# A change to a kernel

A Trainium2 kernel in raw Bass. Each change is traced through the code before it is run; then its result is given, and at the end why.

## The inputs

From the reference program:

~~~python
D_MODEL = 1024
BATCH = 1
SEQ = 512
DEPTH = 2
GRID_W = 64
CTX_LEN = 256
EPS = 1e-6
RET_HEADS = 8
RET_DV = D_MODEL // RET_HEADS
RET_DK = RET_DV // 2
RET_CHUNK = 128
ROPE_BASE = 10000.0
CONF_WIDTH = D_MODEL // 2
CONF_TAPS = 31
HY_WIDTH = D_MODEL // 2
HY_ORDER = 2
HY_SHORT_TAPS = 3
HY_BANDS = 16
HY_EMB = 2 * HY_BANDS + 1
HY_HIDDEN = 64
HY_DECAY_SHORT_PCT = 0.3
HY_DECAY_LONG_PCT = 1.5
HY_DECAY_TARGET = 1e-2
PEER_HEADS = 8
PEER_NKEYS = 128
PEER_EXPERTS = PEER_NKEYS * PEER_NKEYS
PEER_DKEY = D_MODEL // PEER_HEADS
PEER_TOPK = 16
PEER_TOKEN_BLOCK = 128
N_BRANCH = 3
OFF_Q = 0
OFF_K = OFF_Q + RET_HEADS * RET_DK
OFF_V = OFF_K + RET_HEADS * RET_DK
OFF_G = OFF_V + RET_HEADS * RET_DV
OFF_CONF = OFF_G + RET_HEADS * RET_DV
OFF_HY = OFF_CONF + 2 * CONF_WIDTH
OFF_GATE = OFF_HY + (HY_ORDER + 1) * HY_WIDTH
IN_COLS = OFF_GATE + N_BRANCH * D_MODEL
kernel_name = "hybrid_retention_conformer_hyena_peer_dit"
~~~

The reference program's inputs, by name, type and shape:

~~~text
x: float32 [1, 512, 1024]
c: float32 [1, 1024]
ctx: float32 [1, 256, 1024]
c_ctx: float32 [1024]
ada_w: float32 [2, 1024, 6144]
ada_b: float32 [2, 6144]
norm1_g: float32 [2, 1024]
norm2_g: float32 [2, 1024]
w_in: float32 [2, 1024, 8704]
ret_decay_logit: float32 [2, 2, 8]
ret_gn_g: float32 [2, 1024]
w_br_ret: float32 [2, 1024, 1024]
conf_dw_w: float32 [2, 31, 512]
conf_dw_b: float32 [2, 512]
conf_ln_g: float32 [2, 512]
conf_ln_b: float32 [2, 512]
w_br_conf: float32 [2, 512, 1024]
hy_short_w: float32 [2, 3, 1536]
hy_short_b: float32 [2, 1536]
hy_w1: float32 [2, 33, 64]
hy_b1: float32 [2, 64]
hy_freq: float32 [2, 64]
hy_w2: float32 [2, 64, 64]
hy_b2: float32 [2, 64]
hy_w3: float32 [2, 64, 2048]
hy_b3: float32 [2, 2048]
hy_bias: float32 [2, 2, 512]
w_br_hy: float32 [2, 512, 1024]
w_out: float32 [2, 1024, 1024]
peer_wq: float32 [2, 1024, 1024]
peer_keys: float32 [2, 8, 2, 128, 64]
peer_u: float32 [2, 16384, 1024]
peer_v: float32 [2, 16384, 1024]
final_g: float32 [1024]
~~~

## The kernel

This version passes the check below. Parts that the changes do not touch are left out, as marked.

~~~python
import math
from contextlib import ExitStack
import numpy as np
import concourse.bass as bass
from concourse import mybir
F32 = mybir.dt.float32
U32 = mybir.dt.uint32
F32R = mybir.dt.float32r
ALU = mybir.AluOpType
ACT = mybir.ActivationFunctionType
AX = mybir.AxisListType
ds = bass.ds
P = 128
D = 1024
KC = D // P
SEQ, CTX = 512, 256
# ... lines 17 to 34 left out
NPAR = _at
class Count:
    def __init__(self, nc, stack, name):
        self.sem = stack.enter_context(nc.semaphore(name))
        self.base = 0
    def at(self, n):
        return n + self.base
    def add(self, n):
        self.base += n
def build(nc, xT, cT, ctxT, final_g, ada, mix, peer_u, peer_uv, peer_rows, peer_v, par, hw1, hw2, hw3, keys, k_mats, k_rope,
          k_dec, k_decc, k_feat_x, k_feat_c, k_win_x, k_win_c, k_dft_x, k_dft_c, out):
    stack = ExitStack()
    with stack:
        M0 = -(-(14208 + NPAR + 265) // 8) * 8
# ... lines 49 to 51 left out
        ps = stack.enter_context(nc.psum_tensor("psum", [P, 8, 512], F32))
# ... lines 53 to 59 left out
        loaded = [new(f"weights_loaded_{k}") for k in range(4)]
        blocks_done = new("blocks_done")
        bank_free = new("bank_free")
        gate_ready = new("gate_ready")
        consts_in = new("consts_loaded")
        store_done = new("store_done")
        pe_a, pe_b = new("pe_first"), new("pe_second")
        dve_a, dve_b, dve_c = new("dve_first"), new("dve_second"), new("dve_third")
        act_a, act_b = new("act_first"), new("act_second")
# ... lines 69 to 73 left out
        block_hi, block_lo = new("block_rounded"), new("block_split")
        w_ready = new("w_split")
        rows_out, columns_done = new("ada_rows_out"), new("ada_columns_done")
# ... lines 77 to 88 left out
        def area(at, *shape):
            n = int(np.prod(shape))
            v = flat(at, n)
            if len(shape) == 2:
                v = v.rearrange("p (a b) -> p a b", b=shape[1])
            if len(shape) == 3:
                v = v.rearrange("p (a b c) -> p a b c", b=shape[1], c=shape[2])
            return v
        T_OF = {"X": SEQ, "C": CTX}
# ... lines 98 to 101 left out
        ring = area(9216, 4, 1024)
        mats = area(13312, 7, 128)
        ident, rotate, mean_d, mean_c, mean_h, ones, iota = (mats[:, n, :] for n in range(7))
        pars = area(14208, NPAR)
# ... lines 106 to 108 left out
        cs = area(o + 128, 8, 2)
        cs_sig = area(o + 144, 8, 2)
# ... lines 111 to 118 left out
        runs = []
# ... lines 120 to 137 left out
        def load_ahead(eng, n):
            at, j = place[0] + 4, 0
            ahead = order[at:at + n]
            while j < len(ahead):
                kind, l, first = ahead[j]
# ... lines 143 to 145 left out
                if kind != "peer" and whole > 4:
                    with eng.Fori(0, whole // 4) as i:
                        for k in range(4):
                            eng.wait_ge(blocks_done.sem, blocks_done.at(4 * i + (j + k + 1)))
                            eng.dma_start(ring[:, k, :], tables[kind][l, ds(4 * i + (first + k), 1)].rearrange("o p n -> p (o n)"))\
                               .then_inc(loaded[k].sem, 16)
                else:
                    for k in range(whole):
                        eng.wait_ge(blocks_done.sem, blocks_done.at(j + k + 1))
                        eng.dma_start(ring[:, k, :], block_of(ahead[j + k])).then_inc(loaded[k].sem, 16)
                j += whole
        def streamed(n, products):
            place[0] += n
            blocks_done.add(n)
            bank_free.add(products)
            for k in range(4):
                loaded[k].add(16 * n // 4)
        def pe_linear(pe, first, n, act, T):
            with pe.Fori(0, n // 4) as i:
                for k in range(4):
                    pe.wait_ge(loaded[k].sem, loaded[k].at(16 * i + (4 * first + 16)))
                    pe.wait_ge(bank_free.sem, bank_free.at(4 * i + (first + k + 1)))
# ... lines 168 to 170 left out
                    last.then_inc(blocks_done.sem, 1)
        def split_tensor(name, at, *shape):
            return nc.alloc_sbuf_tensor_at(name, [P] + list(shape), F32R, offset=sb_at + 4 * at)
        ring_lo = split_tensor("ring_lo", 9216, 4, 1024)
        def pe_products(pe, out, lhs, rhs, first, last):
            for j, (x, y) in enumerate(((0, 0), (0, 1), (1, 0))):
                done = pe.matmul(out, lhs[x], rhs[y], start=first and j == 0, stop=last and j == 2)
            return done
        def act_round(act, x, hi):
            for kc in range(x.shape[1]):
                act.activation(hi[:, kc, :], x[:, kc, :], ACT.Copy).then_inc(act_a.sem, 1)
        def dve_rest(dve, x, hi, lo, n):
            for kc in range(x.shape[1]):
                dve.wait_ge(act_a.sem, act_a.at(n + kc + 1))
                last = dve.tensor_tensor(lo[:, kc, :], x[:, kc, :], hi[:, kc, :].bitcast(F32), ALU.subtract)
            last.then_inc(dve_a.sem, 1)
        def act_round_block(act, hi2, j, n, k):
            act.wait_ge(loaded[k % 4].sem, loaded[k % 4].at(4 * j + (16 * (k // 4) + 16)))
            act.wait_ge(blocks_done.sem, blocks_done.at(j + (k - 1)))
            act.activation(hi2[:, k % 2, :], ring[:, k % 4, :], ACT.Copy).then_inc(block_hi.sem, 1)
        def dve_rest_block(dve, hi2, n, k):
            dve.wait_ge(block_hi.sem, block_hi.at(n + (k + 1)))
            dve.tensor_tensor(ring_lo[:, k % 4, :], ring[:, k % 4, :], hi2[:, k % 2, :].bitcast(F32), ALU.subtract)\
               .then_inc(block_lo.sem, 1)
        def skewed(eng, n, prepare, finish, begun, more, unrolled=False):
# ... lines 196 to 202 left out
            elif n > 4:
                with eng.Fori(0, n // 4 - 1) as i:
# ... lines 205 to 211 left out
        def pe_split_linear(pe, hi2, first, n0, n, x, T):
            with pe.Fori(0, n // 4) as i:
                for k in range(4):
                    pe.wait_ge(block_lo.sem, block_lo.at(4 * i + (n0 + k + 1)))
                    pe.wait_ge(bank_free.sem, bank_free.at(4 * i + (first + k + 1)))
                    for kc in range(KC):
                        c = slice(kc * P, (kc + 1) * P)
# ... lines 219 to 224 stand in the diff
        ctx_h = area(M0 + 37008, D)
        ctx_out = area(8192, D)
        def gather_ctx(pool, table, bufs, first, end):
            for q in range(end - first):
                if q >= len(bufs):
                    pool.wait_ge(ctx_free.sem, ctx_free.at(q - len(bufs) + 1))
                pool.indirect_dma_start(bufs[q % len(bufs)], None, table,
                                        bass.IndirectOffsetOnAxis(ap=ctx_id[:, first + q:first + q + 1], axis=0))\
                    .then_inc(ctx_rows_in[q % len(bufs)].sem, 16)
        def ctx_dots(dve, bufs, first, end):
            for q in range(first, end):
# ... lines 236 to 239 left out
        def ctx_adds(dve, bufs, start, first, end):
            for q in range(first, end):
# ... lines 242 to 251 left out
        with nc.Block() as block:
            @block.sync
            def _(sp):
                for k in range(4):
                    sp.dma_start(ring[:, k, :], ada[0, k]).then_inc(loaded[k].sem, 16)
                sp.dma_start(res_flat["X"], xT).then_inc(consts_in.sem, 16)
                sp.dma_start(res_flat["C"], ctxT).then_inc(consts_in.sem, 16)
# ... lines 259 to 277 stand in the diff
        def pe_ada_block(pe, x, c, k):
            pe.wait_ge(loaded[k].sem, loaded[k].at(16 * x + (16 * c + 16)))
            for kc in range(KC):
                last = pe.matmul(ps[0:2, 5 + c, k * P:(k + 1) * P], cs[:, kc, :],
                                 ring[:, k, kc * P:(kc + 1) * P], start=kc == 0, stop=kc == KC - 1)
            last.then_inc(blocks_done.sem, 1)
        def pe_ada_columns(pe, x):
            for c in range(3):
                pe.wait_ge(rows_out.sem, rows_out.at(x + (c + 1)))
                for k in range(4):
                    last = pe.matmul(ada_columns[:, ds(8 * x + (8 * c + 2 * k), 2)],
                                     ada_rows[0:2, c, k * P:(k + 1) * P], ident[0:2, 0:2], start=True, stop=True)
                last.then_inc(columns_done.sem, 1)
        def pe_ada(pe, x):
            for c in range(3):
                for k in range(4):
                    pe_ada_block(pe, x, c, k)
            pe_ada_columns(pe, x)
        def act_ada_row(act, x, c):
            act.wait_ge(blocks_done.sem, blocks_done.at(4 * x + (4 * c + 4)))
            act.activation(ada_rows[0:2, c, :], ps[0:2, 5 + c, :], ACT.Copy).then_inc(rows_out.sem, 1)
        def act_ada(act, x):
            for c in range(3):
                act_ada_row(act, x, c)
        def dve_ada(dve):
            dve.wait_ge(columns_done.sem, columns_done.at(12))
            dve.tensor_copy(ada_raw, ada_columns)
        def counted_ada():
# ... lines 306 to 333 stand in the diff
                    act.activation(lt[:, 1, :], lt[:, 0, :], ACT.Exp).then_inc(act_a.sem, 1)
                @block.vector
# ... lines 336 to 342 stand in the diff
                    dve.wait_ge(act_a.sem, act_a.at(1))
                    dve.tensor_scalar(z2, y, 2.0, None, ALU.add)
                    dve.drain()
# ... lines 346 to 359 left out
                    b = par_of("ada_b").unsqueeze(2).broadcast_to([P, 48, 2])
                    dve.tensor_tensor(mod, ada_raw.rearrange("p (a b) -> p a b", b=2), b, ALU.add)
                    dve.drain()
                    for norm in range(2):
                        g = par_of("n1" if norm == 0 else "n2")
                        for s in range(2):
# ... lines 366 to 375 stand in the diff
            feat, h1, h2, rr = area(a, L), area(a + 512, L), area(a + 1024, L), area(a + 1536, L)
            w1, w2, w3 = area(a + 2048, HID), area(a + 2112, HID), area(a + 2176, 2048)
            a += 4224
# ... lines 379 to 389 left out
            k_feat, k_win, k_dft = (k_feat_x, k_win_x, k_dft_x) if s == "X" else (k_feat_c, k_win_c, k_dft_c)
# ... lines 391 to 394 left out
            with nc.Block() as block:
                @block.sync
                def _(sp):
                    sp.dma_start(feat[0:EMB, :], k_feat).then_inc(consts_in.sem, 16)
                    sp.dma_start(w1[0:EMB, :], hw1[l]).then_inc(consts_in.sem, 16)
                    sp.dma_start(w2[0:HID, :], hw2[l]).then_inc(consts_in.sem, 16)
# ... lines 401 to 406 stand in the diff
                                     stage[:, o].rearrange("p k r c -> p (k r c)")).then_inc(store_done.sem, 16)
                    sp.wait_ge(store_done.sem, store_done.at(32))
                @block.tensor
                def _(pe):
                    def energies(n):
                        for o in range(2):
                            for d in range(2):
                                pe.wait_ge(act_b.sem, act_b.at(4 * n + 2 * o + d + 1))
                                pe.matmul(ps[:, 4 + o, :], ones, sq[:, 2 * o + d, :], start=n == d == 0,
# ... lines 416 to 423 stand in the diff
                            j = 4 * n + q
                            if j >= 4:
# ... lines 426 to 431 stand in the diff
                    pe.wait_ge(gates_in[1].sem, gates_in[1].at(16))
                    j = 0
                    for o in range(2):
                        for kt in range(nt):
                            for r in range(2):
                                if j >= 4:
                                    pe.wait_ge(dve_b.sem, dve_b.at(j - 3))
                                for n in range(nt):
                                    last = pe.matmul(ps[:, j % 4, :], dft[:, n, r, kt * P:(kt + 1) * P],
# ... lines 441 to 453 stand in the diff
                                if n > 0:
                                    act.wait_ge(pe_b.sem, pe_b.at(4 * n + 2 * o + d - 3))
                                act.activation(sq[:, 2 * o + d, :], ab[:, n, d, o, :], ACT.Square).then_inc(act_b.sem, 1)
# ... lines 457 to 465 stand in the diff
                        hh, r = h[0:HID, :], rr[0:HID, :]
                        dve.tensor_scalar(hh, ps[0:HID, bank, 0:L], mlp[0:HID, col:col + 1], mlp[0:HID, 1:2], ALU.add, ALU.mult)
                        dve.drain()
# ... lines 469 to 473 left out
                        dve.drain()
                        dve.scalar_tensor_tensor(hh, r, -HI, hh, ALU.mult, ALU.add)
                        dve.drain()
# ... lines 477 to 484 stand in the diff
                                dve.wait_ge(pe_a.sem, pe_a.at(2 + j + 1))
                                dve.tensor_tensor(hb[:, d, :], ps[:, 2 * o + d, :], win[:, n, d, :], ALU.mult)\
                                   .then_inc(dve_a.sem, 1)
                            dve.drain()
                            dve.tensor_tensor(ab[:, n, 0, o, :], hb[:, 0, :], hb[:, 1, :], ALU.add)
                            last = dve.tensor_tensor(ab[:, n, 1, o, :], hb[:, 0, :], hb[:, 1, :], ALU.subtract)
# ... lines 491 to 499 left out
                    for o in range(2):
                        for kt in range(nt):
                            for r in range(2):
                                dve.wait_ge(pe_a.sem, pe_a.at(2 + 4 * nt + j + 1))
# ... lines 504 to 509 stand in the diff
            store_done.add(32)
            pe_a.add(2 + 4 * nt + 4 * nt)
            pe_b.add(4 * nt)
            act_a.add(2)
            act_b.add(4 * nt)
            dve_a.add(2 + 4 * nt)
# ... lines 516 to 521 stand in the diff
                @block.scalar
                def _(act):
                    for kc in range(KC):
                        act.activation(dst[:, kc, :], res[s][:, kc, :], ACT.Square).then_inc(act_a.sem, 1)
                    act.wait_ge(pe_a.sem, pe_a.at(1))
                    act.activation(rs, ps[:, 7, 0:T], ACT.Sqrt, bias=eps).then_inc(root_ready.sem, 1)
                    for kc in range(KC):
                        act.wait_ge(dve_a.sem, dve_a.at(kc + 1))
# ... lines 530 to 533 left out
                        else:
                            act.activation(dst[:, kc, :], dst[:, kc, :], ACT.Copy, scale=fin_g[:, kc:kc + 1])
                @block.tensor
                def _(pe):
                    for kc in range(KC):
                        pe.wait_ge(act_a.sem, act_a.at(kc + 1))
                        last = pe.matmul(ps[:, 7, 0:T], mean_d, dst[:, kc, :], start=kc == 0, stop=kc == KC - 1)
                    last.then_inc(pe_a.sem, 1)
                @block.vector
                def _(dve):
                    dve.wait_ge(root_ready.sem, root_ready.at(1))
                    dve.reciprocal(rs, rs)
                    dve.drain()
                    for kc in range(KC):
                        dve.tensor_tensor(dst[:, kc, :], res[s][:, kc, :], rs, ALU.mult).then_inc(dve_a.sem, 1)
# ... lines 549 to 551 left out
            dve_a.add(KC)
        def places(s):
            T = T_OF[s]
# ... lines 555 to 561 left out
            m["k_dft"] = k_dft_x if s == "X" else k_dft_c
# ... lines 563 to 576 left out
        both = {s: places(s) for s in ("C", "X")}
        def stage_project(s, m, full, beside=False):
# ... lines 579 to 586 left out
            with nc.Block() as block:
                @block.sync
                def _(sp):
                    if beside:
                        sp.dma_start(ctx_id, ctx_ids_d[1]).then_inc(ctx_in.sem, 16)
                        sp.dma_start(ctx_h, ctx_rows_d[1]).then_inc(ctx_in.sem, 16)
                    load_ahead(sp, total)
                if beside:
                    @block.gpsimd
                    def _(pool):
                        pool.wait_ge(ctx_in.sem, ctx_in.at(32))
                        gather_ctx(pool, peer_rows, bufs, 0, P)
                @block.tensor
                def _(pe):
                    pe.wait_ge(dve_a.sem, dve_a.at(1))
                    pe_split_linear(pe, hi2, 0, 0, n_qk, (u_hi, u_lo), T)
                    with pe.Fori(0, 2) as i:
                        for k in range(4):
                            pe.wait_ge(loaded[k].sem, loaded[k].at(16 * i + (4 * n_qk + 16)))
# ... lines 606 to 610 left out
                            last.then_inc(blocks_done.sem, 1)
# ... lines 612 to 614 left out
                def _(act):
                    def rounder(first, n0):
                        return lambda j, k: act_round_block(act, hi2, j + first, n0, k)
                    def sigmoid(first):
                        def finish(i, k):
                            act.wait_ge(blocks_done.sem, blocks_done.at(4 * i + (first + k + 1)))
                            act.wait_ge(bank_free.sem, bank_free.at(4 * i + (first + k + 1)))
# ... lines 622 to 633 left out
                def _(dve):
                    def rest(n0):
                        return lambda j, k: dve_rest_block(dve, hi2, j + n0, k)
                    def keep_qk(i, k):
                        dve.wait_ge(blocks_done.sem, blocks_done.at(4 * i + (k + 1)))
                        dve.tensor_copy(qk[:, ds(4 * T * i + (off + k) * T, T)], ps[:, k, 0:T]).then_inc(bank_free.sem, 1)
                    def keep_v(i, k):
                        dve.wait_ge(blocks_done.sem, blocks_done.at(4 * i + (n_qk + k + 1)))
# ... lines 642 to 662 left out
                    def keep_hp(i, k):
                        dve.wait_ge(blocks_done.sem, blocks_done.at(4 * i + (32 + k + 1)))
# ... lines 665 to 699 left out
        def stage_rope(m):
# ... lines 701 to 703 left out
            with nc.Block() as block:
                @block.sync
                def _(sp):
                    sp.dma_start(cos, k_rope[0]).then_inc(consts_in.sem, 16)
                    sp.dma_start(sin, k_rope[1]).then_inc(consts_in.sem, 16)
                @block.tensor
                def _(pe):
                    for n in range(8):
                        if n >= 2:
                            pe.wait_ge(dve_a.sem, dve_a.at(n - 1))
                        pe.matmul(ps[:, n % 2, :], rotate, qk[:, n * 512:(n + 1) * 512], start=True, stop=True)\
                          .then_inc(pe_a.sem, 1)
                @block.vector
                def _(dve):
                    dve.wait_ge(consts_in.sem, consts_in.at(32))
                    for n in range(8):
                        x = qk[:, n * 512:(n + 1) * 512]
                        dve.wait_ge(pe_a.sem, pe_a.at(n + 1))
                        dve.tensor_tensor(t[:, n % 2, :], ps[:, n % 2, :], sin, ALU.mult).then_inc(dve_a.sem, 1)
                        dve.tensor_tensor(x, x, cos, ALU.mult)
                        dve.drain()
                        dve.tensor_tensor(x, x, t[:, n % 2, :], ALU.add)
# ... lines 726 to 728 left out
        def stage_retention(s, m):
            T, nt = m["T"], m["nt"]
            own = [("own", j) for j in range(nt)]
            tiles = own + ([("ctx", j) for j in range(2)] if s == "X" else [])
# ... lines 733 to 764 left out
            with nc.Block() as block:
                @block.sync
                def _(sp):
                    sp.dma_start(lag, k_dec).then_inc(consts_in.sem, 16)
                    sp.dma_start(decc.rearrange("p a b -> p (a b)"), k_decc).then_inc(consts_in.sem, 16)
                @block.scalar
                def _(act):
# ... lines 772 to 785 left out
                    def step(x, c):
# ... lines 787 to 793 left out
                        act.activation(o_s, ps[:, 2 + 3 * (c % 2), 0:T], ACT.Copy).then_inc(act_b.sem, 1)
                    act.wait_ge(consts_in.sem, consts_in.at(32))
# ... lines 796 to 834 left out
                def _(dve):
# ... lines 836 to 847 left out
                    def centre(x, c):
                        dve.wait_ge(mean_ready.sem, mean_ready.at(x + (c + 1)))
                        dve.tensor_tensor(o_c, o_s, ps[:, 3, 0:T], ALU.subtract).then_inc(dve_b.sem, 1)
                    def end(x, c):
# ... lines 852 to 891 left out
                    dve.wait_ge(consts_in.sem, consts_in.at(32))
# ... lines 893 to 903 left out
        def stage_conformer(s, m):
# ... lines 905 to 917 left out
            with nc.Block() as block:
                @block.sync
                def _(sp):
                    sp.dma_start(m["fwd"].rearrange("p a b c -> p (a b c)"), m["k_dft"][0]).then_inc(consts_in.sem, 16)
                    load_ahead(sp, 16)
                @block.tensor
                def _(pe):
                    def merge_block(i, k):
                        pe.wait_ge(loaded[k].sem, loaded[k].at(16 * i + 16))
# ... lines 927 to 931 left out
                        last.then_inc(blocks_done.sem, 1)
# ... lines 933 to 941 left out
                    pe.wait_ge(dve_a.sem, dve_a.at(1))
# ... lines 943 to 948 left out
                def _(act):
                    def gate(i, k):
                        act.wait_ge(blocks_done.sem, blocks_done.at(4 * i + (k + 1)))
# ... lines 952 to 957 left out
                    act.wait_ge(dve_a.sem, dve_a.at(2))
# ... lines 959 to 962 left out
                    act.wait_ge(dve_a.sem, dve_a.at(3))
                    act.activation(sg, hc, ACT.Sigmoid).then_inc(act_a.sem, 1)
                @block.vector
                def _(dve):
                    def merge(i, k):
                        dve.wait_ge(blocks_done.sem, blocks_done.at(4 * i + (k + 1)))
# ... lines 969 to 985 left out
                    dve.drain().then_inc(dve_a.sem, 1)
                    merge(3, 1)
                    dve.wait_ge(pe_a.sem, pe_a.at(1))
                    dve.tensor_tensor(hc, hc, ps[:, 4, 0:T].unsqueeze(1).broadcast_to([P, 4, T]), ALU.subtract).then_inc(dve_a.sem, 1)
# ... lines 990 to 996 left out
                    last.then_inc(dve_a.sem, 1)
# ... lines 998 to 1001 left out
                def _(pool):
                    w, b = par_of("hsw"), par_of("hsb")
                    for c in range(12):
                        pool.tensor_scalar(hs[:, c, :], m["hp"][:, c, 0:T], w[:, c:c + 1], b[:, c:c + 1], ALU.mult, ALU.add)
                    for tap in (1, 2):
                        for c in range(12):
                            pool.drain()
                            pool.tensor_scalar(part, m["hp"][:, c, tap:tap + T], w[:, tap * 12 + c:tap * 12 + c + 1], None, ALU.mult)
                            pool.drain()
                            pool.tensor_tensor(hs[:, c, :], hs[:, c, :], part, ALU.add)
# ... lines 1012 to 1019 left out
        def stage_hyena(s, m, beside=False):
# ... lines 1021 to 1033 left out
            with nc.Block() as block:
                if beside:
                    @block.gpsimd
                    def _(pool):
                        pool.wait_ge(ctx_in.sem, ctx_in.at(32))
                        gather_ctx(pool, peer_v, bufs, 0, HYENA_ADDS)
                    @block.scalar
                    def _(act):
                        act.activation(ctx_weight, ctx_weight, ACT.Gelu_apprx_tanh).then_inc(ctx_gelu.sem, 1)
                @block.sync
                def _(sp):
# ... lines 1045 to 1047 left out
                    sp.dma_start(inv.rearrange("p a b c -> p (a b c)"), k_dft[1]).then_inc(consts_in.sem, 16)
                    for o in range(2):
                        if o == 1:
                            sp.wait_ge(dve_a.sem, dve_a.at(1))
# ... lines 1052 to 1149 left out
                    def _(pool):
                        gather_ctx(pool, peer_v, bufs, HYENA_ADDS, P)
                @block.sync
                def _(sp):
                    load_ahead(sp, 24)
# ... lines 1155 to 1238 left out
                def _(sp):
                    load_ahead(sp, 8)
                @block.tensor
                def _(pe):
                    pe.wait_ge(dve_a.sem, dve_a.at(1))
                    pe_split_linear(pe, hi2, 0, 0, 8, (x_hi, x_lo), T)
                @block.scalar
                def _(act):
                    act_round(act, x, x_hi)
                    skewed(act, 8, lambda j, k: act_round_block(act, hi2, j, 0, k), lambda i, k: None, False, False)
                @block.vector
                def _(dve):
                    def keep(i, k):
                        dve.wait_ge(blocks_done.sem, blocks_done.at(4 * i + (k + 1)))
                        evacuate(dve, i, k).then_inc(bank_free.sem, 1)
                    dve_rest(dve, x, x_hi, x_lo, 0)
                    skewed(dve, 8, lambda j, k: dve_rest_block(dve, hi2, j, k), keep, False, False)
# ... lines 1256 to 1263 left out
            def add(dve, i, k):
                x = res_flat[s][:, ds(4 * T * i + k * T, T)]
                gate = mod_flat[:, ds(8 * i + (2 * (16 + k) + SEG[s]), 1)]
                return dve.scalar_tensor_tensor(x, ps[:, k, 0:T], gate, x, ALU.mult, ALU.add)
# ... lines 1268 to 1297 left out
        def stage_select(l, s, with_ada):
# ... lines 1299 to 1329 left out
            with nc.Block() as block:
                @block.sync
                def _(sp):
# ... lines 1333 to 1337 left out
                    def load(n, first, end):
                        for k in range(first, end):
# ... lines 1340 to 1342 left out
                            sp.dma_start(ring[:, k % 4, :], source).then_inc(loaded[k % 4].sem, 16)
# ... lines 1344 to 1353 left out
                def _(pe):
# ... lines 1355 to 1364 left out
                    def turn(t):
                        pe.wait_ge(dve_a.sem, dve_a.at(t + 1))
# ... lines 1367 to 1380 left out
                    pe.wait_ge(consts_in.sem, consts_in.at(16))
# ... lines 1382 to 1438 left out
                def _(dve):
# ... lines 1440 to 1548 left out
                    for n in range(dense):
                        pick(n)
                        weights(picked[:, 2, :].rearrange("p (h k) -> p h k", k=TOPK)).then_inc(dve_a.sem, 1)
# ... lines 1552 to 1558 left out
                        dve.tensor_scalar(row_id[0] if s == "X" else ctx_ids[t], row_f, float(l * NK * P), None, ALU.add)
# ... lines 1560 to 1597 left out
                def _(pe):
                    for t in range(2):
                        for kc in range(KC):
                            last = pe.transpose(ps[:, 2 * t + kc // 4, (kc % 4) * P:(kc % 4 + 1) * P], x[:, kc, P * t:P * t + P], ident)
                        last.then_inc(pe_a.sem, 1)
                @block.scalar
                def _(act):
                    for t in range(2):
                        act.wait_ge(pe_a.sem, pe_a.at(t + 1))
                        act.activation(ctx_turned[:, t, :], ps[:, 2 * t:2 * t + 2, :].rearrange("p a b -> p (a b)"), ACT.Copy)\
                           .then_inc(act_a.sem, 1)
                @block.sync
                def _(sp):
                    for t in range(2):
                        sp.dma_start(ctx_ids_d[t], ctx_ids[t]).then_inc(store_done.sem, 16)
                        sp.dma_start(ctx_gates_d[t], ctx_gates[t]).then_inc(store_done.sem, 16)
                    for t in range(2):
                        sp.wait_ge(act_a.sem, act_a.at(t + 1))
                        sp.dma_start(ctx_rows_d[t], ctx_turned[:, t, :]).then_inc(store_done.sem, 16)
                    sp.wait_ge(store_done.sem, store_done.at(96))
# ... lines 1618 to 1620 left out
        def stage_split(l):
            two = len(GATHERED[l]) == 2
            with nc.Block() as block:
                if two:
                    @block.sync
                    def _(sp):
                        sp.dma_start(row_id[1], ctx_ids_d[0]).then_inc(ctx_in.sem, 16)
                        sp.dma_start(gate_in, ctx_gates_d[0]).then_inc(ctx_in.sem, 16)
                        for half in range(2):
                            sp.wait_ge(gate_stored[half].sem, gate_stored[half].at(0))
                        sp.dma_start(h_rows[1], ctx_rows_d[0]).then_inc(ctx_in.sem, 16)
                        sp.wait_ge(ctx_in.sem, ctx_in.at(48))
                @block.scalar
                def _(act):
                    for kc in range(KC):
                        act.activation(h_hi[:, kc, :], ht["X"][:, kc, 0:TD], ACT.Copy).then_inc(act_a.sem, 1)
                    for half in range(2):
                        act.wait_ge(gate_stored[half].sem, gate_stored[half].at(0))
                    act.wait_ge(pe_a.sem, pe_a.at(1))
                    act.activation(h_rows[0], ps[:, 0:2, :].rearrange("p a b -> p (a b)"), ACT.Copy)
                @block.tensor
                def _(pe):
                    for kc in range(KC):
                        last = pe.transpose(ps[:, kc // 4, (kc % 4) * P:(kc % 4 + 1) * P], ht["X"][:, kc, TD:SEQ], ident)
                    last.then_inc(pe_a.sem, 1)
# ... lines 1646 to 1657 left out
                        dve.tensor_tensor(h_lo[:, kc, :], ht["X"][:, kc, 0:TD], h_hi[:, kc, :].bitcast(F32), ALU.subtract)
# ... lines 1659 to 1662 left out
        def stage_experts(l):
# ... lines 1664 to 1680 left out
            with nc.Block() as block:
                @block.sync
                def _(sp):
# ... lines 1684 to 1686 left out
                    def step(b, k):
                        if at_most(b, k, NK - 2):
                            sp.wait_ge(a_ready.sem, a_ready.at(b + (k + 1)))
                            sp.dma_start(ring[:, k % 2, :], peer_u[l, ds(b + (k + 2), 1)].rearrange("o p n -> p (o n)"))\
                              .then_inc(loaded[k % 2].sem, 16)
                        if past(b, k, 1) and at_most(b, k, NK - 1):
                            sp.wait_ge(o_done.sem, o_done.at(b + k))
                            sp.dma_start(ring[:, 2 + (k + 1) % 2, :], peer_uv[ds((b + (l * NK + k + 1)) * P, P), D:2 * D])\
                              .then_inc(loaded[2 + (k + 1) % 2].sem, 16)
# ... lines 1696 to 1703 left out
                    for k, entry in enumerate(kinds):
# ... lines 1705 to 1708 left out
                        sp.dma_start(ring[:, k, :], block_of(entry)).then_inc(loaded[k].sem, 16)
                @block.gpsimd
                def _(pool):
                    for q in range(NK * G):
                        if q >= NBUF:
                            pool.wait_ge(rows_free.sem, rows_free.at(q - NBUF + 1))
                        pool.indirect_dma_start(rows[q % NBUF], None, peer_uv,
                                                bass.IndirectOffsetOnAxis(ap=row_id[q % G][:, q // G:q // G + 1], axis=0))\
                            .then_inc(rows_in[q % NBUF].sem, 16)
# ... lines 1718 to 1747 left out
                def _(act):
                    def round_u(b, k):
                        act.wait_ge(loaded[k % 2].sem, loaded[k % 2].at(8 * b + (16 * (k // 2) + 16)))
                        act.activation(u_ring_hi[:, k % 2, :], ring[:, k % 2, :], ACT.Copy).then_inc(u_hi.sem, 1)
                    def round_v(b, k):
                        act.wait_ge(loaded[2 + k % 2].sem, loaded[2 + k % 2].at(8 * b + (16 * (k // 2) + 16)))
                        act.activation(v_ring_hi[:, k % 2, :], ring[:, 2 + k % 2, :], ACT.Copy).then_inc(v_hi.sem, 1)
# ... lines 1755 to 1771 left out
                def _(dve):
# ... lines 1773 to 1776 left out
                    def rest_v(b, k):
                        dve.wait_ge(v_hi.sem, v_hi.at(b + (k + 1)))
                        dve.tensor_tensor(ring_lo[:, 2 + k % 2, :], ring[:, 2 + k % 2, :], v_ring_hi[:, k % 2, :].bitcast(F32),
                                          ALU.subtract).then_inc(v_split.sem, 1)
                    def weigh(b, k):
# ... lines 1782 to 1792 left out
                        dve.tensor_tensor(w_lo[:, k % 2, :], x, hi.bitcast(F32), ALU.subtract).then_inc(w_ready.sem, 1)
# ... lines 1794 to 1834 left out
        def stage_merge_experts(l):
            parts = [("X", dense_rows + o_rows[0:1])]
            if l < DEPTH - 1:
                parts.append(("C", [o_rows[1], ctx_out]))
            with nc.Block() as block:
                @block.scalar
                def _(act):
                    for q in range(DENSE):
                        act.activation(dense_rows[q], ps[:, 2 * q:2 * q + 2, :].rearrange("p a b -> p (a b)"), ACT.Copy)\
                           .then_inc(act_a.sem, 1)
                @block.tensor
                def _(pe):
                    pe.wait_ge(act_a.sem, act_a.at(DENSE))
                    for n, (s, tiles) in enumerate(parts):
                        for kc in range(KC):
                            if n > 0:
                                pe.wait_ge(dve_a.sem, dve_a.at(KC * (n - 1) + kc + 1))
                            for t, x in enumerate(tiles):
                                last = pe.transpose(ps[:, kc, t * P:(t + 1) * P], x[:, kc * P:(kc + 1) * P], ident)
                            last.then_inc(pe_a.sem, 1)
                @block.vector
                def _(dve):
                    for n, (s, tiles) in enumerate(parts):
                        for kc in range(KC):
                            dve.wait_ge(pe_a.sem, pe_a.at(KC * n + kc + 1))
                            x = res[s][:, kc, :]
                            dve.scalar_tensor_tensor(x, ps[:, kc, 0:T_OF[s]], mod[:, 40 + kc, SEG[s]:SEG[s] + 1], x,
                                                     ALU.mult, ALU.add).then_inc(dve_a.sem, 1)
            act_a.add(DENSE)
            pe_a.add(KC * len(parts))
            dve_a.add(KC * len(parts))
        def choose(l, s):
            stage_norm(s, 1, ht[s], area(small, T_OF[s]))
            def keep(dve, i, k):
                T = T_OF[s]
                return dve.tensor_copy(qp[:, ds(4 * T * i + k * T, T)], ps[:, k, 0:T])
            stage_linear(s, ht[s], query_split[s], keep)
            stage_select(l, s, l < DEPTH - 1 and s == "X")
        def experts(l):
# ... lines 1874 to 1886 stand in the diff
                stage_park()
            else:
                m = both["C"]
                stage_norm("C", 0, m["u"], area(m["rest"], CTX))
                stage_project("C", m, False)
            mixer(l, "X")
            choose(l, "X")
            experts(l)
        m = both["X"]
        stage_norm("X", 2, m["u"], area(m["rest"], SEQ))
        with nc.Block() as block:
            @block.sync
            def _(sp):
                sp.dma_start(out, m["u"].rearrange("p a b -> p (a b)")).then_inc(store_done.sem, 16)
                sp.wait_ge(store_done.sem, store_done.at(16))
# ... lines 1902 to 1946 left out
def kernel(x, c, ctx, c_ctx, ada_w, ada_b, norm1_g, norm2_g, w_in, ret_decay_logit, ret_gn_g, w_br_ret, conf_dw_w,
# ... lines 1948 to 1953 left out
    mix, par, keys = [], [], []
# ... lines 1955 to 1977 left out
        par.append(np.concatenate([parts[n] for n in _cols], 1))
# ... lines 1979 to 2005 left out
~~~

## The check

Each version is built for the chip and then run in the instruction-level simulator with its race detector on. The run must end, and the outputs must be finite and agree with the reference within bounds. A version can fail by a data race, a semaphore race, a deadlock, NaN or inf, wrong values, a read of memory that it has not written, or a refusal by the build. The simulator fills memory that was never written with NaN and refuses most reads of bytes that still belong to an earlier tile. The race detector takes semaphore waits and drains, with what follows from them, as order. Queue order serves between TensorE's matmuls and transposes, except in the row-tile case below; on another engine it does not order a compute instruction's write after an earlier compute instruction's read, whatever the distance. It also counts as data races, when nothing orders them, two engines on one PSUM bank and 32-partition quadrant, reads included; two matmuls from different row tiles of one tiling mode into one bank and quadrant; and two Pool instructions in which different Q7 cores both read or both write the same 16 partitions, the cores being counted from each operand's start partition. A wait on an engine's compute instruction covers its earlier compute instructions. Most reads of SBUF or PSUM bytes last written under another tensor's name are refused, padding included.

## Change 1, to the kernel above

~~~diff
--- before.py
+++ after.py
@@ -219,6 +219,8 @@
                         last = pe_products(pe, ps[:, k, 0:T], (hi2[:, k % 2, c], ring_lo[:, k, c]),
                                            (x[0][:, kc, :], x[1][:, kc, :]), kc == 0, kc == KC - 1)
                     last.then_inc(blocks_done.sem, 1)
+        cs_pair = split_tensor("cs_pair", M0 + 38016, KC, 34)
+        ada_hi = split_tensor("ada_hi", M0 + 33920, 4, 1024)
         ctx_weight = area(M0 + 38312, P)
         ctx_id = area(M0 + 38160, P).bitcast(U32)
         ctx_gate = area(M0 + 38032, P)
@@ -259,19 +261,27 @@
                 sp.dma_start(mats.rearrange("p a b -> p (a b)"), k_mats).then_inc(consts_in.sem, 16)
                 sp.dma_start(cs.rearrange("p a b -> p (a b)"), cT).then_inc(consts_in.sem, 16)
                 sp.dma_start(fin_g, final_g).then_inc(consts_in.sem, 16)
-                sp.wait_ge(consts_in.sem, consts_in.at(80))
+                sp.dma_start(pars, par[0]).then_inc(consts_in.sem, 16)
+                sp.wait_ge(consts_in.sem, consts_in.at(96))
             @block.scalar
             def _(act):
-                act.wait_ge(consts_in.sem, consts_in.at(80))
+                act.wait_ge(consts_in.sem, consts_in.at(96))
                 act.activation(cs_sig, cs, ACT.Sigmoid).then_inc(act_a.sem, 1)
+                act.wait_ge(dve_a.sem, dve_a.at(1))
+                act.activation(cs_pair[:, :, 0:2], cs, ACT.Copy).then_inc(act_a.sem, 1)
             @block.vector
             def _(dve):
                 dve.memset(eps, EPS)
                 dve.memset(lt[:, 0, :], 0.0).then_inc(bank_free.sem, 4)
                 dve.wait_ge(act_a.sem, act_a.at(1))
-                dve.tensor_tensor(cs, cs, cs_sig, ALU.mult)
-        consts_in.add(80)
-        act_a.add(1)
+                dve.tensor_scalar(cs_pair[:, :, :], ones[:, 0:1].unsqueeze(2).broadcast_to([P, KC, 34]), 0.0, None, ALU.mult)
+                dve.drain()
+                dve.tensor_tensor(cs, cs, cs_sig, ALU.mult).then_inc(dve_a.sem, 1)
+                dve.wait_ge(act_a.sem, act_a.at(2))
+                dve.tensor_tensor(cs_pair[:, :, 32:34], cs, cs_pair[:, :, 0:2].bitcast(F32), ALU.subtract)
+        consts_in.add(96)
+        act_a.add(2)
+        dve_a.add(1)
         ada_rows = area(6144, 3, 512)
         ada_raw = area(7680, 96)
         ada_columns = ps[:, 4, 384:480]
@@ -306,28 +316,55 @@
             rows_out.add(12)
             columns_done.add(12)
             streamed(48, 0)
-        def stage_ada():
-            with nc.Block() as block:
-                @block.sync
-                def _(sp):
-                    load_ahead(sp, 48)
-                @block.tensor
-                def _(pe):
-                    with pe.Fori(0, 4) as i:
-                        pe_ada(pe, 3 * i)
-                @block.scalar
-                def _(act):
-                    with act.Fori(0, 4) as i:
-                        act_ada(act, 3 * i)
-                @block.vector
-                def _(dve):
-                    dve_ada(dve)
-            counted_ada()
+        first_columns = ps[:, 7, 384:480]
+        def first_ada_round(act, first, end, n0):
+            for n in range(first, end):
+                j = n - n0
+                act.wait_ge(loaded[n % 4].sem, loaded[n % 4].at(16 * (j // 4) + 16))
+                if j >= 4:
+                    act.wait_ge(blocks_done.sem, blocks_done.at(j - 3))
+                act.activation(ada_hi[:, n % 4, :], ring[:, n % 4, :], ACT.Copy).then_inc(block_hi.sem, 1)
+                if n % 3 == 0 and j >= 2:
+                    first_ada_row(act, n // 3 - 1, n0)
+        def first_ada_row(act, g, n0):
+            act.wait_ge(blocks_done.sem, blocks_done.at(3 * g + 3 - n0))
+            act.activation(ada_rows[0:34, g % 3, 0:384], ps[0:34, 6 + g % 2, 0:384], ACT.Copy).then_inc(rows_out.sem, 1)
+        def first_ada_rest(dve, first, end, n0):
+            for n in range(first, end):
+                dve.wait_ge(block_hi.sem, block_hi.at(n - n0 + 1))
+                dve.tensor_tensor(ring_lo[:, n % 4, :], ring[:, n % 4, :], ada_hi[:, n % 4, :].bitcast(F32), ALU.subtract)\
+                   .then_inc(block_lo.sem, 1)
+        def first_ada_products(pe, first, end, n0):
+            for n in range(first, end):
+                g = n // 3
+                c = slice(P * (n % 3), P * (n % 3) + P)
+                pe.wait_ge(block_lo.sem, block_lo.at(n - n0 + 1))
+                if n % 3 == 0 and g >= 2:
+                    pe.wait_ge(rows_out.sem, rows_out.at(g - 1))
+                for kc in range(KC):
+                    x = slice(kc * P, (kc + 1) * P)
+                    last = pe.matmul(ps[0:34, 6 + g % 2, c], cs_pair[:, kc, :], ada_hi[:, n % 4, x], start=kc == 0, stop=kc == KC - 1)
+                    if kc < KC - 1:
+                        pe.matmul(ps[0:2, 6 + g % 2, c], cs_pair[:, kc, 0:2], ring_lo[:, n % 4, x], start=False, stop=False)
+                        if kc == KC - 2:
+                            pe.matmul(ps[0:2, 6 + g % 2, c], cs_pair[:, KC - 1, 0:2], ring_lo[:, n % 4, (KC - 1) * P:], start=False, stop=False)
+                last.then_inc(blocks_done.sem, 1)
+                if n % 3 == 1 and g > 0:
+                    first_ada_columns(pe, g - 1)
+        def first_ada_columns(pe, g):
+            pe.wait_ge(rows_out.sem, rows_out.at(g + 1))
+            for k in range(3):
+                to = first_columns[:, 2 * (3 * g + k):2 * (3 * g + k) + 2]
+                for at in (0, 32):
+                    last = pe.matmul(to, ada_rows[at:at + 2, g % 3, k * P:(k + 1) * P], ident[at:at + 2, at:at + 2],
+                                     start=at == 0, stop=at == 32)
+            last.then_inc(columns_done.sem, 1)
         def stage_modulation(l):
             with nc.Block() as block:
-                @block.sync
-                def _(sp):
-                    sp.dma_start(pars, par[l]).then_inc(consts_in.sem, 16)
+                if l > 0:
+                    @block.sync
+                    def _(sp):
+                        sp.dma_start(pars, par[l]).then_inc(consts_in.sem, 16)
                 @block.scalar
                 def _(act):
                     act.wait_ge(dve_a.sem, dve_a.at(1))
@@ -336,7 +373,7 @@
                 def _(dve):
                     x, y, z, z2, r = (lt[:, n, :] for n in range(5))
                     logit = par_of("logit")
-                    dve.wait_ge(consts_in.sem, consts_in.at(16))
+                    dve.wait_ge(consts_in.sem, consts_in.at(16 if l > 0 else 0))
                     dve.tensor_scalar(x, logit, -1.0, None, ALU.mult)
                     dve.drain()
                     dve.tensor_tensor(x, x, logit, ALU.min).then_inc(dve_a.sem, 1)
@@ -366,10 +403,16 @@
                             j = 8 * (1 + 3 * norm)
                             dve.scalar_tensor_tensor(amp[:, 2 * norm + s, :], mod[:, j:j + 8, s], 1.0, g,
                                                      ALU.add, ALU.mult)
-            consts_in.add(16)
+            if l > 0:
+                consts_in.add(16)
             dve_a.add(1)
             act_a.add(1)
         def stage_filters(l, s):
+            n0, n1 = {(0, "C"): (0, 16), (0, "X"): (16, 48)}.get((l, s), (0, 0))
+            def at(sixteenth):
+                return n0 + (n1 - n0) * sixteenth // 16
+            tiles = T_OF[s] // P
+            AFTER = [8 + 4 * (n + 1) // tiles for n in range(tiles)]
             L = T_OF[s]
             nt = L // P
             a = M0
@@ -401,6 +444,8 @@
                     sp.dma_start(w3[0:HID + 1, :], hw3[l]).then_inc(consts_in.sem, 16)
                     sp.dma_start(win.rearrange("p a b c -> p (a b c)"), k_win).then_inc(gates_in[0].sem, 16)
                     sp.dma_start(dft.rearrange("p a b c -> p (a b c)"), k_dft[0]).then_inc(gates_in[1].sem, 16)
+                    if n1:
+                        load_ahead(sp, n1 - n0)
                     sp.wait_ge(dve_b.sem, dve_b.at(2 * nt * 2))
                     for o in range(2):
                         sp.dma_start(spec_d[SEG[s], o, :, 0:nt * 1024],
@@ -416,8 +461,10 @@
                                           stop=(n, d) == (nt - 1, 1)).then_inc(pe_b.sem, 1)
                     pe.wait_ge(consts_in.sem, consts_in.at(64))
                     pe.matmul(ps[0:HID, 4, 0:L], w1[0:EMB, :], feat[0:EMB, :], start=True, stop=True).then_inc(pe_a.sem, 1)
+                    first_ada_products(pe, at(0), at(4), n0)
                     pe.wait_ge(act_a.sem, act_a.at(1))
                     pe.matmul(ps[0:HID, 5, 0:L], w2[0:HID, :], h1[0:HID, :], start=True, stop=True).then_inc(pe_a.sem, 1)
+                    first_ada_products(pe, at(4), at(8), n0)
                     pe.wait_ge(act_a.sem, act_a.at(2))
                     for n in range(nt):
                         for q in range(4):
@@ -426,6 +473,7 @@
                                 pe.wait_ge(dve_a.sem, dve_a.at(2 + j - 3))
                             pe.matmul(ps[:, q, :], h2[0:HID + 1, n * P:(n + 1) * P], w3[0:HID + 1, q * 512:(q + 1) * 512],
                                       start=True, stop=True).then_inc(pe_a.sem, 1)
+                        first_ada_products(pe, at(AFTER[n - 1] if n else 8), at(AFTER[n]), n0)
                         if n > 0:
                             energies(n - 1)
                     energies(nt - 1)
@@ -441,13 +489,20 @@
                                                      ab[:, n, r, o, :], start=n == 0, stop=n == nt - 1)
                                 last.then_inc(pe_a.sem, 1)
                                 j += 1
+                                if j % nt == 0:
+                                    first_ada_products(pe, at(11 + j // nt), at(12 + j // nt), n0)
+                    if n1 == 48:
+                        first_ada_columns(pe, 15)
                 @block.scalar
                 def _(act):
+                    first_ada_round(act, at(0), at(4), n0)
                     act.wait_ge(dve_a.sem, dve_a.at(1))
                     act.activation(h1[0:HID, :], h1[0:HID, :], ACT.Sin).then_inc(act_a.sem, 1)
+                    first_ada_round(act, at(4), at(8), n0)
                     act.wait_ge(dve_a.sem, dve_a.at(2))
                     act.activation(h2[0:HID, :], h2[0:HID, :], ACT.Sin).then_inc(act_a.sem, 1)
                     for n in range(nt):
+                        first_ada_round(act, at(AFTER[n - 1] if n else 8), at(AFTER[n]), n0)
                         act.wait_ge(dve_c.sem, dve_c.at(n + 1))
                         for o in range(2):
                             for d in range(2):
@@ -457,9 +512,13 @@
                     for o in range(2):
                         act.wait_ge(pe_b.sem, pe_b.at(4 * nt - 2 + 2 * o))
                         act.activation(inv[:, o, :], ps[:, 4 + o, :], ACT.Sqrt, scale=0.5, bias=eps).then_inc(root_ready.sem, 1)
+                    first_ada_round(act, at(12), at(16), n0)
+                    if n1 == 48:
+                        first_ada_row(act, 15, n0)
                 @block.vector
                 def _(dve):
                     dve.memset(h2[64:65, :], 1.0)
+                    first_ada_rest(dve, at(0), at(2), n0)
                     dve.wait_ge(consts_in.sem, consts_in.at(64))
                     for layer, (bank, h, col) in enumerate(((4, h1, 0), (5, h2, 2))):
                         dve.wait_ge(pe_a.sem, pe_a.at(layer + 1))
@@ -477,8 +536,13 @@
                         dve.scalar_tensor_tensor(hh, r, -LO, hh, ALU.mult, ALU.add)
                         dve.drain()
                         dve.tensor_scalar(hh, hh, 3.1415925, -3.1415925, ALU.min, ALU.max).then_inc(dve_a.sem, 1)
+                        if layer == 0:
+                            first_ada_rest(dve, at(2), at(6), n0)
+                        else:
+                            first_ada_rest(dve, at(6), at(8), n0)
                     dve.wait_ge(gates_in[0].sem, gates_in[0].at(16))
                     for n in range(nt):
+                        first_ada_rest(dve, at(AFTER[n - 1] if n else 8), at(AFTER[n]), n0)
                         for o in range(2):
                             for d in range(2):
                                 j = 4 * n + 2 * o + d
@@ -504,6 +568,11 @@
                                 dve.scalar_tensor_tensor(stage[:, o, kt, r, :], ps[:, j % 4, :], 1.0 / L, inv[:, o, :],
                                                          ALU.mult, ALU.mult).then_inc(dve_b.sem, 1)
                                 j += 1
+                                if j % nt == 0:
+                                    first_ada_rest(dve, at(11 + j // nt), at(12 + j // nt), n0)
+                    if n1 == 48:
+                        dve.wait_ge(columns_done.sem, columns_done.at(16))
+                        dve.tensor_copy(ada_raw, first_columns)
             consts_in.add(64)
             for c in gates_in:
                 c.add(16)
@@ -516,6 +585,13 @@
             root_ready.add(2)
             dve_b.add(4 * nt)
             dve_c.add(nt)
+            if n1:
+                block_hi.add(n1 - n0)
+                block_lo.add(n1 - n0)
+                streamed(n1 - n0, 0)
+            if n1 == 48:
+                rows_out.add(16)
+                columns_done.add(16)
         def stage_norm(s, norm, dst, rs):
             T = T_OF[s]
             with nc.Block() as block:
@@ -1874,13 +1950,15 @@
             stage_split(l)
             stage_experts(l)
             stage_merge_experts(l)
-        stage_ada()
         for l in range(DEPTH):
             last = l == DEPTH - 1
-            stage_modulation(l)
             if not last:
                 stage_filters(l, "C")
-            stage_filters(l, "X")
+                stage_filters(l, "X")
+                stage_modulation(l)
+            else:
+                stage_modulation(l)
+                stage_filters(l, "X")
             if not last:
                 mixer(l, "C")
                 choose(l, "C")
~~~

### Trace

1. The hunks, in order.
- New F32R tensors `cs_pair` [P, 8, 34] at M0+38016 and `ada_hi` [P, 4, 1024] at M0+33920.
- Prologue: `pars` load added, `consts_in` 80→96. ACT writes `cs_pair[:, :, 0:2]`; DVE zeroes `cs_pair` and writes columns 32:34; `act_a` +2, `dve_a` +1.
- `stage_ada` removed. New: `first_columns = ps[:, 7, 384:480]` and `first_ada_round/row/rest/products/columns`, on banks 6 and 7, `ring`, `ring_lo`, `ada_rows`, with `loaded`, `blocks_done`, `block_hi`, `block_lo`, `rows_out`, `columns_done`.
- `stage_modulation`: the `pars` load, its wait and its count only for l > 0.
- `stage_filters`: ranges n0, n1, a function `at`, `AFTER`; SP gains `load_ahead`; PE, ACT and DVE interleave the new calls; DVE copies `ada_raw`; counters are advanced.
- Main loop: for layer 0, filters C and X run before modulation.

2. Prologue. Six increments of 16 (res X, res C, mats, cs, fin_g, pars) give 96, which matches the wait. DVE waits `act_a.at(1)`; ACT's sigmoid came after its own wait on 96, so the read of `ones` follows the `mats` load. Does ACT's write of `cs_pair[:, :, 0:2]` race the zeroing? The zeroing is followed by `dve.drain()`, then by the multiply that increments `dve_a`, and ACT waits `dve_a.at(1)`. The subtraction waits `act_a.at(2)`, which follows from that multiply too. All 34 columns are written under the name `cs_pair`. M0+33920+4096 = M0+38016, so the two tensors touch without overlapping. Whether the filter areas reach M0+33920 is decided in lines left out.

3. Ranges. For (0, "C"): n0=0, n1=16, `at(x)` = x, tiles = 2, AFTER = [10, 12]. For (0, "X"): `at(x)` = 16+2x, tiles = 4, AFTER = [9, 10, 11, 12]. In the spectral loop j runs to 4·nt, so `j // nt` = 1..4 gives `at(12)`..`at(16)`. Each engine covers n0..n1 once. For layer 1, n0 = n1 = 0 and every loop is empty.

4. Ring slots, stage C. Block n=0: ACT waits `loaded[0].at(16)`, met by the prologue load. Block n=4: ACT waits `loaded[0].at(32)`; `load_ahead` issues that load after `blocks_done.at(1)`. Overwriting `ada_hi[:, 0]` waits `blocks_done.at(j-3)` = 1. The last matmul of a block is the `ada_hi` one at kc=7, and the `ring_lo` product for kc=7 is issued at kc=6, so the increment covers every read of both slots. DVE's write of `ring_lo[:, 0]` waits `block_hi.at(5)`, which follows from `blocks_done.at(1)`. In stage X, j restarts at 0 after `streamed(16, 0)` has added 64 to each `loaded`, so `loaded[0].at(16)` is the load made ahead during stage C. `ring_lo` lies over `ring` at 9216, so the DMA writes under one name, DVE rewrites as `ring_lo`, and PE reads `ring_lo`: the name matches the last writer.

5. Row copies and `rows_out`. `first_ada_row(act, n//3-1)` runs at n = 3, 6, 9, 12, 15 in stage C (g = 0..4) and waits `blocks_done.at(3g+3)`. In stage X, n=18 has j=2, so g=5 waits `blocks_done.at(18-16)` = 2, that is blocks 16 and 17. Group 5 thus spans both stages in bank 7, columns 0:384. `rows_out` is not advanced until the end of stage X, so `at(g+1)` counts from 0 through 16, and `rows_out.add(16)` agrees. `columns_done`: g = 0..3 at n = 4, 7, 10, 13; g = 4..14 at n = 16..46; g=15 at the end; 16 in all.

6. Is there a wait cycle in stage C? PE runs blocks 0–3 before the second MLP matmul. Blocks 2 and 3 need DVE `rest(2..6)`, which follows the layer-0 increment of `dve_a`. ACT's round 3 needs only `loaded`, and row 0 needs `blocks_done` 3, which PE reaches once DVE has done block 2. DVE block 4 needs ACT round 4, after the first Sin, which needs `dve_a.at(1)`, already given. No cycle in these trips. In the spectral part PE block 12 needs DVE `rest(12)`, after DVE's j=2, which needs PE's j=2, issued before it. The ACT rounds 12–16 follow the Sqrt, which waits on `energies`, issued before the spectral loop. The chain advances.

7. Bank 7 shared by `first_columns` and odd groups. Group g odd accumulates in bank 7, columns 0:384, partitions 0:34. At n=4 (g=1), `first_ada_columns(pe, 0)` writes bank 7, columns 384:390, after block 4 has closed and before block 5 opens with `start=True`. No group is open, so the cleared written-bits do no harm; the Trainium skill, "PSUM — Partial Sum Buffer", states that `first_mm` clears bits and leaves data.
Does ACT read bank 7 while PE writes it? At n=7, columns(1) waits `rows_out.at(2)`, the copy of bank 7 itself. The next ACT read of bank 7, row 3, waits `blocks_done.at(12)`; columns(2) was issued at n=10, before block 11, so the wait covers it. At n=9 PE waits `rows_out.at(g-1)` = 2 before rewriting bank 7. DVE's final read waits `columns_done.at(16)`, which follows `rows_out.at(16)`. Cross-engine access is ordered.

8. The pair of matmuls in `first_ada_columns`. The loop `for at in (0, 32)` issues, for k=0, g=0:
- at=0: out `ps[:, 7, 384:386]`, lhsT `ada_rows[0:2, 0, 0:128]`, rhs `ident[0:2, 0:2]`, `start=True`.
- at=32: the same out, lhsT `ada_rows[32:34, 0, 0:128]`, rhs `ident[32:34, 32:34]`, `start=False`.
Both have K=2 and M=128, so they have the same tile shape. The Trainium skill, "TensorE: Matmul & The Clock Gate", states that the row tile follows the partition where `lhsT` and `rhs` start: the first is row tile 0 and the second row tile 32. Both write the same two columns of bank 7 on all 128 partitions. Is there a wait between them? The only wait, `rows_out.at(g + 1)`, stands before the k loop, and the only increment comes after the sixth matmul. There is no semaphore and no drain inside the loop. Queue order does not serve across row tiles of one tiling mode, and the check counts two unordered matmuls from different row tiles of one tiling mode into one bank and quadrant as a race. The Trainium skill, "PSUM — Partial Sum Buffer", reports silently wrong sums for such pairs at 1–2 columns. The old `pe_ada_columns` used partitions 0:2 only, a single row tile.

9. Remaining places. `ada_rows[0:34, g % 3]` is rewritten for g+3 after `blocks_done.at(3g+12)`, later than columns(g) at n=3g+4. The filters now read `pars` before modulation, and the prologue loads `par[0]`. Column index 2·(3g+k) = 2·block keeps the old layout up to 96. Whether the build accepts F32R matmuls with 34 and 2 output partitions, or the broadcast input of the zeroing, the Trainium skill does not say.

10. Weighing. No printed line shows a refusal by the build, a hang or an unwritten read before block 4 of stage C. At that point `first_ada_columns(pe, 0)` issues two unordered matmuls from row tiles 0 and 32 into the same bank and quadrants, on every schedule. A build refusal of the new F32R operands would come earlier but is only possible. The forecast is a data race in PSUM bank 7.

Verdict before the run: it fails with a data race (chance of passing: 10 in 100).

### Result

The version failed with a data race.

~~~text
PsumBankConflict: PSUM bank conflict (core 0): PE WRITE(psum) and the earlier PE WRITE(psum) both use PSUM bank 7, partitions 0-31, and nothing orders them: the earlier instruction is PE instruction #83 and engine PE is only synchronized with PE instructions through #49. PSUM collision: two Tensor Engine matmuls from different row tiles (stationary operands at SBUF partitions 0 and 32, tiling mode 32x128) write the same PSUM bank quadrant (partitions 0-127 and 0-127) without ordering. The PE array runs different row tiles of one tiling mode concurrently; on trn2 this is NRT error 1004 (PSUM_COLLISION) at 4 or more fp32 columns per matmul and silently wrong sums at 1-2 columns.
Prior Instruction I-280 :  PE Matmult wait:S[ada_rows_out]>=1 out=[dt.float32@psum_set+3968:[[4096, 128], [1, 2]]] in=[dt.float32@kept_set+13312:[[14760, 2], [1, 2]], dt.float32@kept_set+6144:[[14760, 2], [1, 128]]] start_tensor_calc=True stop_tensor_calc=False tile_size=(32, 128) tile_position=(0, 0) 
Current Instruction I-281 :  PE Matmult out=[dt.float32@psum_set+3968:[[4096, 128], [1, 2]]] in=[dt.float32@kept_set+485664:[[14760, 2], [1, 2]], dt.float32@kept_set+478464:[[14760, 2], [1, 128]]] start_tensor_calc=False stop_tensor_calc=True tile_size=(32, 128) tile_position=(32, 0) 
~~~

## Trying a fix

Step 8 found it: psum offset 3968 is bank 7, column 384, and I-280 and I-281 are its `at=0` and `at=32` products at tile_position (0, 0) and (32, 0). A repair must put both halves on one row tile, where queue order serves.

~~~diff
--- before.py
+++ after.py
@@ -357,5 +357,5 @@
                 to = first_columns[:, 2 * (3 * g + k):2 * (3 * g + k) + 2]
                 for at in (0, 32):
-                    last = pe.matmul(to, ada_rows[at:at + 2, g % 3, k * P:(k + 1) * P], ident[at:at + 2, at:at + 2],
+                    last = pe.matmul(to, ada_rows[0:34, g % 3, k * P:(k + 1) * P], ident[0:34, at:at + 2],
                                      start=at == 0, stop=at == 32)
             last.then_inc(columns_done.sem, 1)
~~~

Both products now start at partition 0 with K=34, so they share a row tile. `ident[0:34, at:at + 2]` selects rows 0:2, then 32:34, and their sum is unchanged. Rows 2:32 are newly read: `first_ada_row` writes them, and zeroed `cs_pair` columns make them zero. No count or space changes. The remaining risk is a fault hidden until now, likely an overlap of `ada_hi` or `ada_rows` with left-out filter areas. A pass is more likely than not. Chance of passing: 77 in 100.

The patched version passed the check.

The run confirms that the build, the simulator and its race detector accept the two K=34 products; the patched version was not run on a chip. The patch cures the fault: both products start at partition 0, so queue order serves between them. It gives up nothing that the change set out to do: the split halves are still summed in PSUM, without an added wait. The sentence above that a repair must put both halves on one row tile is too strong: a semaphore increment on the first product and a wait for it before the second would also order the pair. No other printed place pairs row tiles on one output.

## Why change 1 failed

The rule that decides the case: two matmuls from different row tiles of one tiling mode must not write one bank and quadrant unordered, and queue order does not order them. The Trainium skill, "PSUM — Partial Sum Buffer", is its source. Before the change, `pe_ada_columns` read partitions 0:2 alone.

A chip would be harmed too: that page reports silently wrong sums at 1–2 columns, and each output here has 2 (not run).

The trace in hindsight. Step 8 decided it, and it holds.

The result settles the doubt in steps 9 and 10 about the build: it accepted the F32R matmuls on 34 and 2 partitions and the broadcast input. Step 2 left the overlap of the filter areas with `ada_hi` to left-out lines; the patched version keeps that address and passes the simulator. Step 4 rested partly on left-out lines of `load_ahead`. The trace named no second fault, and the run of the patched version showed none.

To carry over. When a change issues small-K matmuls into one PSUM bank and quadrant, to the same columns or not, compare the start partitions of their operands. Within one tiling mode, different starts, such as 0 and 32, are different row tiles, and queue order does not order their writes to one bank and quadrant. Such a pair can be cured by a semaphore wait or an explicit drain between its two matmuls, by one common row tile, or by different banks or quadrants.
